# A change to a kernel

A Trainium2 kernel in Tile. Each change is traced through the code before it is run; then its result is given, and at the end why.

## The inputs

From the reference program:

~~~python
D_MODEL = 1024
BATCH = 1
SEQ = 1024
DEPTH = 1
CHUNK = 64
BAND_CHUNKS = 9
ATTN_HEADS = 8
HEAD_DIM = 64
ATTN_WIDTH = ATTN_HEADS * HEAD_DIM
POOL_WINDOWS = (2, 4, 8, 16)
POOL_GROUPS = len(POOL_WINDOWS)
POOL_WIDTH = D_MODEL // 2
POOL_GROUP_DIM = POOL_WIDTH // POOL_GROUPS
MAX_REL_DIST = 256
N_REL = 2 * MAX_REL_DIST + 1
D_FF = 2816
CONV_WIDTH = 3
N_BRANCH = 2
IN_WIDTH = 3 * ATTN_WIDTH + POOL_WIDTH + N_BRANCH * D_MODEL
EPS = 1e-6
kernel_name = "hybrid_chunk_attn_pool_sandwich"
_drawn_inputs = setup_inputs
def setup_inputs(seed: int = 0) -> dict:
    key = jax.random.key(seed)
    ks = jax.random.split(key, 20)
    f32 = jnp.float32
    def nrm(k, shape, s):
        return jax.random.normal(k, shape, f32) * s
    return {
        "x": jax.random.normal(ks[0], (BATCH, SEQ, D_MODEL), f32),
        "norm_mix_pre": 1.0 + nrm(ks[1], (DEPTH, D_MODEL), 0.05),
        "w_in": nrm(ks[2], (DEPTH, D_MODEL, IN_WIDTH), D_MODEL ** -0.5),
        "b_gate": nrm(ks[3], (DEPTH, N_BRANCH * D_MODEL), 0.01),
        "rel_bias": nrm(ks[4], (DEPTH, ATTN_HEADS, N_REL), 0.1),
        "w_attn_out": nrm(ks[5], (DEPTH, ATTN_WIDTH, D_MODEL), ATTN_WIDTH ** -0.5),
        "w_pool_group": nrm(ks[6], (DEPTH, POOL_GROUPS, POOL_GROUP_DIM, POOL_GROUP_DIM), POOL_GROUP_DIM ** -0.5),
        "pool_scale": 1.0 + nrm(ks[7], (DEPTH, POOL_WIDTH), 0.1),
        "w_pool_out": nrm(ks[8], (DEPTH, POOL_WIDTH, D_MODEL), POOL_WIDTH ** -0.5),
        "w_o": nrm(ks[9], (DEPTH, D_MODEL, D_MODEL), D_MODEL ** -0.5),
        "norm_mix_post": 1.0 + nrm(ks[10], (DEPTH, D_MODEL), 0.05),
        "norm_ffn_pre": 1.0 + nrm(ks[11], (DEPTH, D_MODEL), 0.05),
        "w_up": nrm(ks[12], (DEPTH, D_MODEL, 2 * D_FF), D_MODEL ** -0.5),
        "conv_w": nrm(ks[13], (DEPTH, CONV_WIDTH, 2 * D_FF), CONV_WIDTH ** -0.5),
        "conv_b": nrm(ks[14], (DEPTH, 2 * D_FF), 0.01),
        "w_down": nrm(ks[15], (DEPTH, D_FF, D_MODEL), D_FF ** -0.5),
        "norm_ffn_post": 1.0 + nrm(ks[16], (DEPTH, D_MODEL), 0.05),
    }
def setup_inputs(seed=0):
    import zlib
    import numpy as np
    out = dict(_drawn_inputs(seed))
    spreads = {}
    factors = {'b_gate': 8.0, 'rel_bias': 6.42, 'conv_b': 7.049}
    for name, (base, spread) in spreads.items():
        noise = np.random.default_rng([zlib.crc32(name.encode()), seed]).standard_normal(out[name].shape)
        drawn = base * np.exp(spread * noise) if base else spread * noise
        out[name] = __import__('jax').numpy.asarray(drawn.astype(out[name].dtype))
    for name, factor in factors.items():
        out[name] = (out[name] * factor).astype(out[name].dtype)
    return out
~~~

## The kernel

This version passes the check below. Parts that the changes do not touch are left out, as marked.

~~~python
from contextlib import ExitStack, nullcontext
import numpy as np
import concourse.bass as bass
import concourse.tile as tile
from concourse import mybir
from concourse._compat import with_exitstack
from concourse.masks import make_identity
F32 = mybir.dt.float32
F32R = mybir.dt.float32r
AF = mybir.ActivationFunctionType
ALU = mybir.AluOpType
PSUM = bass.MemoryType.PSUM
DRAM = bass.MemoryType.DRAM
P = 128
S = 1024
D = 1024
H = 8
DH = 64
DFF = 2816
NG = DFF // P
POOL_WINDOWS = (2, 4, 8, 16)
EPS = 1e-6
C_BGATE = 0
C_PSCALE = 16
C_CB = 20
C_CW = 64
C_INV = 196
NCOL = 212
IN_PAIRS = (
# ... lines 30 to 36 left out
def trunk(ctx, tc, xn, xt, w_first, w_in, cols, gain_pre, bias, w_ao, w_pg, w_po, w_o, gains, w_up, w_dn, out):
    nc = tc.nc
    A, V, G = nc.scalar, nc.vector, nc.gpsimd
    def pool(st, name, bufs, **kw):
        if kw.get("space") is not DRAM:
            kw["reuse_waits"] = "tile"
        return st.enter_context(tc.tile_pool(name=name, bufs=bufs, **kw))
    const = pool(ctx, "const", 1)
    rawp = pool(ctx, "rawp", 6)
    wsp = pool(ctx, "wsp", 4)
    dram = ctx.enter_context(tc.tile_pool(name="dram", bufs=1, space=DRAM))
    q_d = dram.tile([4, 2, P, S], F32, name="q_d")
    k_d = dram.tile([4, 2, P, S], F32, name="k_d")
    v_d = dram.tile([4, 2, P, 1024], F32, name="v_d")
    u_d = dram.tile([4, P, S], F32, name="u_d")
    sig_d = dram.tile([16, P, S], F32, name="sig_d")
    tb_d = dram.tile([8, P, S], F32, name="tb_d")
    x1_d = dram.tile([8, P, D], F32, name="x1_d")
    g_d = dram.tile([NG, P, S], F32, name="g_d")
    c1_d = dram.tile([16, P, 512], F32, name="c1_d")
    e_d = dram.tile([2, 3, P, 512], F32, name="e_d")
    cv = const.tile([P, NCOL], F32, name="cv")
    ident = const.tile([P, P], F32, name="ident")
    def raw_tile(name):
        return rawp.tile([P, 2048], F32, tag="raw", name=name)
    def split(hi, lo, src, eng=None):
        r = A.copy(hi, src)
        (eng or V).tensor_tensor(lo, src, hi.bitcast(F32), ALU.subtract)
        return r
    def mm3(ps, wh, wl, xh, xl, start, stop):
        n = len(wh)
        for i in range(n):
            for p, (a, b) in enumerate(((wh, xh), (wh, xl), (wl, xh))):
                nc.tensor.matmul(
                    ps, a[i], b[i],
                    start=start and i == 0 and p == 0,
                    stop=stop and i == n - 1 and p == 2,
                    skip_group_check=True,
                )
    casts = []
    def split_w(src, name, eng=None, place=None):
        if place is not None:
            wt = place()
            wh, wl = wt[:, 0], wt[:, 1]
        else:
            wh = wsp.tile([P, 4, P], F32R, tag="wh", name=f"wh_{name}")
            wl = wsp.tile([P, 4, P], F32R, tag="wl", name=f"wl_{name}")
        casts.append(split(wh, wl, src, eng))
        return wh, wl
    def half_product(raw, X, psp, name, t, tag, evict, ns=1, ws=None, place=None, eng=None):
        w = raw.rearrange("p (f q k c) -> p f q k c", f=2, q=2, k=4)
        acc = [psp.tile([P, 512], F32, tag=tag, name=f"{name}_{f}{t}") for f in range(2)]
        ws = {} if ws is None else ws
        for n in range(ns):
            c = slice(n * 512 // ns, (n + 1) * 512 // ns)
            for i in range(2):
                for f in range(2):
# ... lines 94 to 96 left out
                    th, tl = X[i, t]
                    mm3(acc[f][:, c], [wh[:, k] for k in range(4)], [wl[:, k] for k in range(4)],
                        [th[:, k, c] for k in range(4)], [tl[:, k, c] for k in range(4)], i == 0, i == 1)
        for f in range(2):
            evict(f, t, acc[f], None)
    def operands(tp, q, X=None):
        X = X or {}
        T = {f"B{i + 1}{j + 1}": x for (i, j), x in X.items()}
        def sp(name, src, tag=None, cols=False):
            tag = tag or name
            hi = tp.tile([P, 4, 512], F32R, tag=f"{tag}h", name=f"{name}h")
            lo = tp.tile([P, 4, 512], F32R, tag=f"{tag}l", name=f"{name}l")
            for c in range(2):
                s = (slice(None), slice(None), slice(256 * c, 256 * c + 256)) if cols else (
                    slice(None), slice(2 * c, 2 * c + 2))
                split(hi[s], lo[s], src[s], G if name in () else None)
            T[name] = (hi, lo)
            return hi, lo
        def sub(o, a, b, eng):
            for c in range(2):
                s = slice(2 * c, 2 * c + 2)
                eng.tensor_tensor(o[:, s], a[:, s], b[:, s], ALU.subtract)
        b11, b12, b21, b22 = q[0, 0], q[0, 1], q[1, 0], q[1, 1]
        def quadrant(i, j):
            X[i, j] = sp(f"B{i + 1}{j + 1}", q[i, j], "T4" if (i, j) == (0, 1) else None, True)
        def rest():
            sub(b11, b12, b11, V)
            sp("T1", b11)
            sub(b12, b22, b12, V)
            sub(b11, b22, b11, V)
            sp("T2", b11)
            sp("T3", b12)
            sub(b21, b21, b11, V)
            sp("T4", b21)
            return T
        return X, quadrant, rest
    class Pair:
        def __init__(self, raw, T, psp, tmp, name, evict, np_=6, eng=G):
            self.early, self.seed, self.eng, self.split, self.tags = False, False, eng, {}, "mm"
            self.weights(raw)
            self.T, self.psp, self.tmp, self.name, self.evict, self.np_ = T, psp, tmp, name, evict, np_
        def weights(self, raw):
            if raw is None:
                return
            w = raw.rearrange("p (f q k c) -> p f q k c", f=2, q=2, k=4)
            self.w11, self.w12, self.w21, self.w22 = w[:, 0, 0], w[:, 0, 1], w[:, 1, 0], w[:, 1, 1]
        def st(self, n):
            return self.tmp.tile([P, 4, P], F32, tag="S", name=f"{n}_{self.name}", bufs=4)
        def pt(self, n):
            return self.tmp.tile([P, 512], F32, tag="pp", name=f"{n}_{self.name}", bufs=self.np_)
        def bank(self, n):
            return self.psp.tile([P, 512], F32, tag=n, name=f"{n}_{self.name}")
        def prep(self, n, wsrc):
            self.split[n] = split_w(wsrc, f"{n}_{self.name}")
        def prod(self, ps, wsrc, tn, start, n):
            if n not in self.split:
                self.prep(n, wsrc)
            wh, wl = self.split.pop(n)
            th, tl = self.T[tn]
            mm3(ps, [wh[:, i] for i in range(4)], [wl[:, i] for i in range(4)],
                [th[:, i] for i in range(4)], [tl[:, i] for i in range(4)], start, True)
        def first(self):
            self.s1 = self.st("s1")
            self.eng.tensor_tensor(self.s1, self.w21, self.w22, ALU.add)
        def sums(self):
            self.s2, self.s4, self.s3 = self.st("s2"), self.st("s4"), self.st("s3")
            self.eng.tensor_tensor(self.s2, self.s1, self.w11, ALU.subtract)
            self.eng.tensor_tensor(self.s4, self.w12, self.s2, ALU.subtract)
            self.eng.tensor_tensor(self.s3, self.w11, self.w21, ALU.subtract)
        def p5(self):
            self.Y = self.bank("Y")
            self.c5 = self.pt("p5")
            self.prod(self.Y, self.s1, "T1", True, "5")
            if self.early and not self.seed:
                V.tensor_tensor(self.c5, self.Y, self.c1, ALU.add)
            else:
                A.copy(self.c5, self.Y)
        def begin(self, w, c1):
            self.early, self.c1 = True, c1
            if w is None:
                return
            w = w.rearrange("p (q k c) -> p q k c", q=2, k=4)
            self.w11, self.w12 = w[:, 0], w[:, 1]
        def p1(self):
            if self.early:
                self.X = self.bank(self.tags[0])
            else:
                self.X = self.bank("X")
                self.c1 = self.pt("p1")
            self.prod(self.X, self.w11, "B11", True, "1")
            A.copy(self.c1, self.X)
        def p2(self):
            Z = self.bank(self.tags[1] if self.early else "Z")
            self.prod(Z, self.w12, "B21", True, "2")
            self.evict(0, 0, Z, self.c1)
        def p6(self):
            self.u2 = self.pt("u2")
            if self.early:
                self.X = self.bank("X")
            if self.seed:
                A.copy(self.X, self.c1)
            self.prod(self.X, self.s2, "T2", self.early and not self.seed, "6")
            if self.early and not self.seed:
                V.tensor_tensor(self.u2, self.X, self.c1, ALU.add)
            else:
                A.copy(self.u2, self.X)
        def p3(self):
            self.prod(self.Y, self.s4, "B22", False, "3")
            self.evict(0, 1, self.Y, self.u2)
        def p7(self, last):
            self.prod(self.X, self.s3, "T3", False, "7")
            if last:
                self.c7 = self.pt("p7")
                A.copy(self.c7, self.X)
            self.evict(1, 1, self.X, self.c5)
        def p4(self, last):
            X, c = (self.bank("Z"), self.c7) if last else (self.X, self.c1 if self.early and not self.seed else None)
            self.prod(X, self.w22, "T4", last, "4")
            self.evict(1, 0, X, c)
    def run_pair(pair, after, hooks=(), begun=False):
        hooks = dict(hooks)
        def hook(n):
            if n in hooks:
                hooks[n]()
# ... lines 221 to 236 left out
    eps = const.tile([P, 1], F32, name="eps")
    G.memset(eps, EPS)
    def rstd_of(r, ssq, tmp, n, off=eps):
        v = tmp.tile([P, n], F32, tag="rs_v", name="rs_v")
        s = tmp.tile([P, n], F32, tag="rs_s", name="rs_s")
        a = tmp.tile([P, n], F32, tag="rs_a", name="rs_a")
# ... lines 243 to 246 left out
            V.scalar_tensor_tensor(a, r, r, v, ALU.mult, ALU.mult)
        else:
            V.tensor_tensor(a, r, r, ALU.mult)
            V.tensor_tensor(a, a, v, ALU.mult)
        V.tensor_scalar(a, a, -0.5, 1.5, ALU.mult, ALU.add)
        V.tensor_tensor(r, r, a, ALU.mult)
        return root
    def transpose_to(q, src, t, ps_tile, ev="AA"):
        js = slice((t % 4) * P, (t % 4) * P + P)
        for i in range(2):
            ps = ps_tile()
            for b in range(4):
                c = (4 * i + b) * P
                nc.tensor.transpose(ps[:, b * P:(b + 1) * P], src[:, c:c + P], ident)
            (A.copy if ev[i] == "A" else V.tensor_copy)(
                q[i, t // 4][:, :, js], ps.rearrange("p (k n) -> p k n", k=4))
    class Halves:
        def __init__(self, *parts):
            self.parts = parts
        def __getitem__(self, at):
            return self.parts[at[1] // 2][:, at[1] % 2]
    mx = [[], []]
    heads, last = {}, {}
    hdp = ExitStack()
    hd = pool(hdp, "heads", 1)
    def load_head(h):
        m, e = h // 2, h % 2
        qk = hd.tile([P, 2, S], F32R, tag=f"qk{e}", name=f"qk{h}")
        kl = hd.tile([P, S], F32R, tag=f"kl{e}", name=f"kl{h}")
        bt = hd.tile([P, 640], F32, tag=f"bt{e}", name=f"bt{h}")
        qs, kh = qk[:, 0], qk[:, 1]
        nc.sync.dma_start(qs.bitcast(F32), q_d[m].rearrange("i (r e) n -> (i r) e n", e=2)[:, e])
        ks = k_d[m].rearrange("i (r e) n -> (i r) e n", e=2)[:, e]
        nc.sync.dma_start(kh.bitcast(F32), ks)
        nc.sync.dma_start(kl[0:64].bitcast(F32), ks[64:128])
        nc.sync.dma_start(kl[64:128].bitcast(F32), ks[0:64])
        last["load"] = nc.sync.dma_start(bt, bias[h])
        heads[h] = qs, kh, kl, bt
    with ExitStack() as ph:
        Tp = pool(ph, "Tp1", 1)
        tmp = pool(ph, "tmp1", 2)
        psp = pool(ph, "ps1", 2, space=PSUM)
        raws = {}
        def load_win(pi):
            raws[pi] = raw_tile(f"win{pi}")
            nc.sync.dma_start(raws[pi], w_in[pi])
        def half_tile(name):
            return tmp.tile([P, 512], F32, tag="pp", bufs=6, name=name)
        def out_tile(f, dt=F32):
            return tmp.tile([P, 512], dt, tag="hl", name=f)
        def two(tag, name):
            return [Tp.tile([P, 4, 512], F32R, tag=tag + x, name=name + x) for x in "hl"]
        XR = [(hd.tile([P, 4, 512], F32R, tag=f"qk{i}", name=f"XRh{i}"),
               Halves(*[hd.tile([P, 2, 512], F32R, tag=f"{x}{i}", name=f"XRl{i}{x}") for x in ("kl", "bt")]))
              for i in range(2)]
        xts = []
        for n, tag in enumerate(("T1h", "T1l", "T2h", "T2l")):
            x2 = Tp.tile([P, 2, D], F32, tag=tag, name=f"x{n}")
            xts += [x2[:, 0], x2[:, 1]]
        sq = Tp.tile([P, D], F32, tag="B22h", name="sq")
        Tp.tile([P, D], F32, tag="B22l", name="b22l")
        wr = [raw_tile(f"wfirst{i}").rearrange("p (k n) -> p k n", k=4) for i in range(2)]
        q = {(i, j): raw_tile(f"xq{i}{j}").rearrange("p (k n) -> p k n", k=4)
             for j in range(2) for i in range(2)}
        for tag in "mYXZ":
            psp.tile([P, 512], F32, tag=tag, name=f"bank{tag}")
        gn = const.tile([P, 8], F32, name="gn")
        A.dma_start(gn, gain_pre)
        NP = len(IN_PAIRS)
        w12 = {}
        def load_w12(n):
            w12[n] = tmp.tile([P, 1024], F32, tag="o", bufs=4, name=f"w12_{n}")
            nc.sync.dma_start(w12[n], w_in[n][:, :1024])
        for c in (slice(0, 1), slice(1, 2), slice(2, 4)):
            nc.sync.dma_start(q[0, 0][:, c], xt[0, 0][:, c])
            nc.sync.dma_start(wr[0][:, c], w_first[0][:, c])
        for c in (slice(0, 2), slice(2, 4)):
            nc.sync.dma_start(q[1, 0][:, c], xt[1, 0][:, c])
            nc.sync.dma_start(wr[1][:, c], w_first[1][:, c])
        load_w12(4)
        for n in range(4):
            nc.sync.dma_start(xts[n], xn[n])
        nc.sync.dma_start(cv, cols)
        load_w12(5)
        nc.sync.dma_start(q[0, 1], xt[0, 1])
        load_w12(6)
        for n in range(4, 8):
            nc.sync.dma_start(xts[n], xn[n])
        load_w12(7)
        nc.sync.dma_start(q[1, 1], xt[1, 1])
        warm = const.tile([P, 1], F32, name="warm")
        G.memset(warm, 1.0)
        A.activation(warm, warm, AF.Sqrt)
        make_identity(nc, ident)
        def gain(i, k):
            return gn[:, 4 * i + k:4 * i + k + 1]
        def split_raw(i, k):
            hi, lo = XR[i]
            A.activation(hi[:, k], q[i, 0][:, k], AF.Identity, scale=gain(i, k))
            V.scalar_tensor_tensor(lo[:, k], q[i, 0][:, k], gain(i, k), hi[:, k].bitcast(F32),
                                   ALU.mult, ALU.subtract)
        def products(acc, i, k):
            place = None if i else lambda: Tp.tile([P, 2, 4, P], F32R, tag=("T3h", "T3l", "T4h", "T4l")[k], name="w0s")
            wh, wl = split_w(wr[i][:, k].rearrange("p (b c) -> p b c", b=4), f"first{i}{k}", None, place)
            th, tl = XR[i]
            for p, (w, x) in enumerate(((wh, th), (wh, tl), (wl, th))):
                for b in range(4):
                    nc.tensor.matmul(acc[b], w[:, b], x[:, k], start=k == p == 0,
                                     stop=k == 3 and p == 2, skip_group_check=True)
        ssq = tmp.tile([P, 8], F32, tag="ssq", name="ssq", bufs=1)
        rst = tmp.tile([P, 8], F32, tag="rst", name="rst", bufs=1)
        Rb = {}
        def scales(j):
            s = slice(4 * j, 4 * j + 4)
            for t in range(4 * j, 4 * j + 4):
                A.activation(sq, xts[t], AF.Square, accum_out=ssq[:, t:t + 1])
            return rstd_of(rst[:, s], ssq[:, s], tmp, 4)
        def spread(j):
            bc = tmp.tile([P, 4, P], F32, tag="S", name=f"bc{j}", bufs=4)
            V.tensor_copy(bc, rst[:, 4 * j:4 * j + 4].unsqueeze(2).to_broadcast([P, 4, P]))
            ps = psp.tile([P, 512], F32, tag="mX"[j == 0], name=f"rps{j}")
            for t in range(4):
                nc.tensor.transpose(ps[:, t * P:(t + 1) * P], bc[:, t], ident)
            Rb[j] = out_tile(f"R{j}") if j else tmp.tile([P, 512], F32, name="R0", bufs=1)
            A.copy(Rb[j], ps)
        def normalise(i, j):
            for k in range(4):
                x = q[i, j][:, k]
                V.scalar_tensor_tensor(x, x, gain(i, k), Rb[j], ALU.mult, ALU.mult)
        T = {"B11": XR[0], "B21": XR[1]}
        def operand(name, src):
            hi, lo = T[name] = two(name, name)
            for c in range(2):
                s = slice(2 * c, 2 * c + 2)
                split(hi[:, s], lo[:, s], src[:, s])
        def sub(o, a, b):
            for c in range(2):
                s = slice(2 * c, 2 * c + 2)
                V.tensor_tensor(o[:, s], a[:, s], b[:, s], ALU.subtract)
        def store_split(dst, src, eng, scale=None):
            d = tmp.tile([P, 2, 512], F32R, tag="o", bufs=4, name="hl")
            hi, lo = d[:, 0], d[:, 1]
            if scale is None:
                split(hi, lo, src)
            else:
                A.activation(hi, src, AF.Copy, scale=scale)
                V.scalar_tensor_tensor(lo, src, scale, hi.bitcast(F32), ALU.mult, ALU.subtract)
            eng.dma_start(dst.rearrange("a p n -> p a n"), d.bitcast(F32))
        vds = []
        def put(fb, f, t, d, src):
# ... lines 397 to 411 left out
        def evict_in(fb):
            def evict(f, t, ps, add):
                d = half_tile(f"d{fb[f]}_{t}")
                if add is not None:
                    V.tensor_tensor(d, ps, add, ALU.add)
                elif fb[f] < 16:
                    A.copy(d, ps)
                if (f, t, fb) == (1, 1, IN_PAIRS[-4]):
                    A.activation(warm, d[:, :1], AF.Exp, scale=0.0)
                put(fb, f, t, d, ps if add is None else d)
            return evict
        def values():
            for b, t, d in vds:
                pv = psp.tile([P, 512], F32, tag="m", name="vps")
                for i in range(4):
                    nc.tensor.transpose(pv[:, i * P:(i + 1) * P], d[:, i * P:(i + 1) * P], ident)
                pv = pv.rearrange("p (k h d) -> p k h d", k=4, h=2)
                vt = tmp.tile([P, 4, 2, 2, DH], F32R, tag="o", bufs=4, name="vt")
                split(vt[:, :, :, 0, :], vt[:, :, :, 1, :], pv)
                nc.sync.dma_start(v_d[b - 8, t], vt.bitcast(F32).rearrange("p k h a d -> p (k h a d)"))
            vds.clear()
        def pooled_load(m):
            u = tmp.tile([P, S], F32, tag="o", name=f"u{m}", bufs=4)
            nc.sync.dma_start(u, u_d[m])
            return u
        def pooled_path(m, u):
            w = POOL_WINDOWS[m]
            src = u
            step = 1
            while step < w:
                dst = tmp.tile([P, S], F32, tag="o", bufs=4, name=f"pl{m}_{step}")
                V.tensor_copy(dst[:, :step], src[:, :step])
                V.tensor_tensor(dst[:, step:], src[:, step:], src[:, :S - step], ALU.add)
                src = dst
                step *= 2
            e = w - 1
            V.tensor_tensor(src[:, :e], src[:, :e], cv[:, C_INV:C_INV + e], ALU.mult)
            V.tensor_tensor(src[:, :e], src[:, :e], u[:, :e], ALU.subtract)
            V.scalar_tensor_tensor(src[:, e:], src[:, e:], 1.0 / w, u[:, e:], ALU.mult, ALU.subtract)
            hi = tmp.tile([P, S], F32R, tag="o", bufs=4, name=f"pdh{m}")
            lo = tmp.tile([P, S], F32R, tag="o", bufs=4, name=f"pdl{m}")
            split(hi, lo, src)
            return m, hi, lo
        def pooled_out(m, hi, lo):
            wg = tmp.tile([P, P], F32, tag="S", bufs=4, name=f"wg{m}")
            nc.sync.dma_start(wg, w_pg[m])
            wgh = out_tile(f"wgh{m}", F32R)[:, :P]
            wgl = out_tile(f"wgl{m}", F32R)[:, :P]
            split(wgh, wgl, wg)
            for j in range(2):
                s = slice(512 * j, 512 * j + 512)
                ps = psp.tile([P, 512], F32, tag="m", name=f"mxp{m}")
                mm3(ps, [wgh], [wgl], [hi[:, s]], [lo[:, s]], True, True)
                mo = half_tile(f"mo{m}")
                A.activation(mo, ps, AF.Identity, scale=cv[:, C_PSCALE + m:C_PSCALE + m + 1])
                split(*(mx[x][m // 2][:, m % 2, s] for x in range(2)), mo)
        first_yb = []
        def split_yb(m):
            wr = tmp.tile([P, 4, P], F32, tag="S", name=f"wr_yb{m}", bufs=4)
            (G if m else nc.sync).dma_start(wr, w_po[m])
            first_yb.append(split_w(wr, f"yb{m}", V))
        pairs = []
        def begin(n):
            p = Pair(None, T, psp, tmp, f"i{n}", None, 6, V if n < 3 else G)
            p.begin(w12.get(n), half_tile(f"c1_{n}"))
            p.seed = True
            p.tags = ("XY", "YZ", "XZ", "Ym")[n - 4 if n < 6 else 2 + n % 2]
            def evict(f, t, ps, add):
                d = half_tile(f"d{IN_PAIRS[n][0]}_0")
                V.tensor_tensor(d, ps, add, ALU.add)
                V.tensor_tensor(d, d, Rb[0], ALU.mult)
                put(IN_PAIRS[n], 0, 0, d, d)
            p.evict = evict
            pairs.append(p)
            return p
        def keep_p1(n):
            A.dma_start(c1_d[n], pairs[n].c1)
        def turn(n):
            p = pairs[n]
            p.weights(raws[n])
            p.c1 = tmp.tile([P, 512], F32, tag="c1", name=f"c1b_{n}", bufs=1)
            nc.sync.dma_start(p.c1, c1_d[n])
            V.tensor_tensor(p.c1, p.c1, Rb[0], ALU.mult)
            p.evict = evict_in(IN_PAIRS[n])
            return p
        acc = [[psp.tile([P, 512], F32, tag=tag, name=f"first{i}{b}") for b, tag in enumerate(t)]
               for i, t in enumerate(("XXYY", "ZZmm"))]
        with tc.manual_schedule(engines={nc.scalar.engine}):
            for i in range(2):
                for k in range(4):
                    split_raw(i, k)
                    products(acc[i], i, k)
            for n in range(4):
                A.copy(begin(n).c1, acc[0][n])
            begin(4)
            pairs[4].prep("1", pairs[4].w11)
            pairs[4].prep("2", pairs[4].w12)
            for n in range(4):
                keep_p1(n)
            scales(0)
        pairs[4].p1()
        keep_p1(4)
        spread(0)
        pairs[4].p2()
        for n in range(4):
            pairs[n].evict(0, 0, acc[1][n], pairs[n].c1)
        load_win(0)
        load_win(1)
        extra = {
            5: (lambda: normalise(0, 0), lambda: scales(1)),
            6: (lambda: spread(1), lambda: normalise(0, 1)),
            7: (lambda: sub(q[0, 0], q[0, 1], q[0, 0]),),
            8: (lambda: operand("T1", q[0, 0]), lambda: normalise(1, 1)),
            9: (lambda: sub(q[0, 0], q[1, 1], q[0, 0]),),
            10: (lambda: operand("T2", q[0, 0]),),
            11: (lambda: operand("B22", q[1, 1]),),
            12: (lambda: normalise(1, 0), lambda: sub(q[0, 1], q[1, 1], q[0, 1])),
            13: (lambda: operand("T3", q[0, 1]),),
            14: (lambda: sub(q[1, 0], q[1, 0], q[0, 0]),),
        }
        for n in range(5, NP):
            if n + 3 < NP:
                load_w12(n + 3)
            p = begin(n)
            with tc.high_priority():
                p.prep("1", p.w11)
            p.p1()
            keep_p1(n)
            with tc.high_priority():
                p.prep("2", p.w12)
            p.p2()
            values()
            for x in extra.get(n, ()):
                x()
        values()
        pair, nxt, third = turn(0), turn(1), pairs[2]
        pair.first()
        pair.sums()
        with tc.high_priority():
            pair.prep("5", pair.s1)
            pair.prep("6", pair.s2)
        pair.p5()
        nxt.first()
        with tc.high_priority():
            nxt.prep("5", nxt.s1)
        pair.prep("3", pair.s4)
        nxt.p5()
        pair.prep("7", pair.s3)
        pair.p6()
        nxt.sums()
        pair.p3()
        operand("T4", q[1, 0])
        nxt.p6()
        nxt.prep("3", nxt.s4)
        nxt.p3()
        pair.p7(False)
        load_win(2)
        load_win(3)
        turn(2)
        third.first()
        nxt.p7(False)
        third.sums()
        pair.p4(False)
        third.p5()
        nxt.p4(False)
        pair, pd = third, None
        for pi in range(2, NP):
            fb = IN_PAIRS[pi]
            for n in (pi + 1, pi + 2):
                if n < NP and n not in raws and (pi < 9 or n == pi + 1):
                    load_win(n)
            if pi in (7, 11):
                for x in range(2):
                    mx[x].append(rawp.tile([P, 2, S], F32R, tag="raw", name=f"mx{x}{pi}"))
            m = {6: 0, 8: 1, 10: 2, 12: 3}.get(pi)
            u = None if m is None else pooled_load(m)
            after = turn(pi + 1) if pi + 1 < NP else None
            run_pair(pair, after,
                     {"p6": lambda: split_yb(0), "p7": lambda: split_yb(1)} if after is None else (), True)
            pair = after
            values()
            if pd is not None:
                pooled_out(*pd)
            pd = None if u is None else pooled_path(m, u)
        load_head(0)
        load_head(1)
    atp = ExitStack()
    ap_ = pool(atp, "atp", 1, side="right")
    ath = ap_.tile([P, 4, S], F32R, name="ath")
    atl = ap_.tile([P, 4, S], F32R, name="atl")
    wrp = pool(atp, "wrp", 2, side="right")
    def load_block(wsrc, m, name):
        wr = wrp.tile([P, 4, P], F32, tag="wr", name=f"wr_{name}{m}")
        nc.sync.dma_start(wr, wsrc[m])
        return wr
    def out_block(wr, m, xh, xl, ps_tile, name, eng=None):
        wh, wl = split_w(wr, f"{name}{m}", eng)
        r = []
        for j in range(2):
            s = slice(512 * j, 512 * j + 512)
            ps = ps_tile(s)
            mm3(ps, [wh[:, i] for i in range(4)], [wl[:, i] for i in range(4)],
                [xh[:, i, s] for i in range(4)], [xl[:, i, s] for i in range(4)], True, True)
            r.append((s, ps))
        return r
    yas = {}
    def load_ya(m):
        st = wrp.tile([P, 2, S], F32, tag="ya", name=f"ya{m}", bufs=3)
        nc.sync.dma_start(st[:, 0], sig_d[m])
        nc.sync.dma_start(st[:, 1], tb_d[m])
        yas[m] = st[:, 0], st[:, 1], load_block(w_ao, m, "ya")
    with ExitStack() as ph:
# ... lines 624 to 628 left out
        psf.tile([P, 512], F32, tag="f", name="bankf")
        def load_pair(m):
            vv = rawp.tile([P, 8, 2, 2, DH], F32R, tag="raw", name=f"vv{m}")
            nc.sync.dma_start(vv.bitcast(F32).rearrange("p (t k) h a d -> p t (k h a d)", t=2),
                              v_d[m].rearrange("t p n -> p t n"))
            vvs[m] = vv
        def load_wy(m):
            wys[m] = atn.tile([P, 4, P], F32, tag="wy", name=f"wr_yb{m}")
            nc.sync.dma_start(wys[m], w_po[m])
        def load_yb(m):
            if 2 < m < 8:
                load_wy(m)
            sg = atn.tile([P, S], F32, tag="sg", name=f"sgb{m}")
            nc.sync.dma_start(sg, sig_d[8 + m])
            ybs[m] = sg
        def scores(h, J):
            qs, kh, kl, bt = heads[h]
            pes = []
            for a in range(2):
# ... lines 648 to 650 left out
                pst = psS.tile([P, 1024], F32, tag="s", name="pst")
# ... lines 652 to 667 left out
                sm = atn.tile([P, 640], F32, tag="sm", name="sm", bufs=3)
                so = sm.rearrange("p (c n) -> p c n", c=2) if n == 640 else sm[:, :n]
                st = atn.tile([P, 4], F32, tag="st", name="st", bufs=6)
                V.tensor_tensor_reduce(so, sv, bv, -1.0, 3e38, ALU.add, ALU.min, st[:, 0:1])
                pe = atn.tile([P, 640], F32, tag="pe", name="pe", bufs=6)
# ... lines 673 to 678 left out
        def transposed(J, pes):
# ... lines 680 to 689 left out
            for runs in banks:
                tp = psT.tile([P, 512], F32, tag="t", name="tp")
# ... lines 692 to 706 left out
        def values_of(h, J):
            m, e = h // 2, h % 2
            vv = vvs[m]
            if J % 2 == 0:
                avs[h] = psf.tile([P, 512], F32, tag="f", name="f")
# ... lines 712 to 724 left out
            sm2 = atn.tile([P, 512], F32, tag="sm2", name="sm2")
# ... lines 726 to 729 left out
        def yb_units():
            for m in range(8):
                sg = ybs[m]
                wh, wl = first_yb[m] if m < 2 else split_w(wys[m], f"yb{m}", V)
                for j in range(2):
                    s = slice(512 * j, 512 * j + 512)
                    ps = psf.tile([P, 512], F32, tag="f" if m == 0 and j else "yb", name="ybp")
                    for i in (0, 2):
# ... lines 738 to 747 left out
                        yield
        with tc.high_priority():
            load_yb(0)
            pend = {0: scores(0, 0)}
# ... lines 752 to 754 left out
        PT = []
        for i in range(2):
            pth = atn.tile([P, 6, 256], F32R, name=f"pth{i}", bufs=1)
            ptl = atn.tile([P, 6, 256], F32R, name=f"ptl{i}", bufs=1)
# ... lines 759 to 763 left out
        NU = [2, 2, 0, 1, 0, 1, 1, 2] + [0, 1, 1, 2] * 5 + [0, 1, 1, 1, 1, 1]
        steps = [(h, J) for h in range(H) for J in range(4)]
        for i in range(len(steps) + 2):
            if 0 < i < len(steps):
                h, J = steps[i]
                if J == 0 and 0 < h < 7:
                    load_head(h + 1)
                    if h % 2:
                        with tc.issue_after(last["load"].ins):
                            load_pair(h // 2 + 1)
                pend[i] = scores(h, J)
            if i == 1:
                with tc.issue_after(last["pst"].ins):
                    for _ in range(NU[i]):
                        next(units)
            if 1 <= i <= len(steps):
                transposed(steps[i - 1][1], pend.pop(i - 1))
            if i == 0:
                with tc.issue_after(last["pst"].ins):
                    for _ in range(NU[i]):
                        next(units)
# ... lines 785 to 798 left out
    mix = [[[(mp if j else home).tile([P, 4, 512], F32R, tag=f"m{i + 1}{x}", name=f"mix{j}{i}{x}")
# ... lines 800 to 802 left out
    def load_wo(k2):
        raw = raw_tile(f"wo{k2}")
        nc.sync.dma_start(raw.rearrange("p (k n) -> p k n", k=2),
                          w_o[2 * k2:2 * k2 + 2].rearrange("k p n -> p k n"))
        return raw
    def split_wo(raw, wop, eng=None):
        for k in range(2):
            hi = wop.tile([P, D], F32R, tag="woh", name="woh")
            lo = wop.tile([P, D], F32R, tag="wol", name="wol")
            split(hi, lo, raw[:, k * D:(k + 1) * D], eng)
            wo.append((hi, lo))
    with ExitStack() as ph:
        psy = pool(ph, "psy", 2, space=PSUM)
        wraw = []
        for m in range(8):
# ... lines 818 to 822 left out
            y = psy.tile([P, S], F32, tag="y", name="y")
            out_block(wr, m, ath, atl, lambda s: y[:, s], "ya", G if m else V)
            for s in (slice(0, S),) if m < 7 else (slice(0, 512), slice(512, S)):
                V.tensor_tensor(sg[:, s], y[:, s], sg[:, s], ALU.mult)
# ... lines 827 to 838 left out
    def load_wup(g):
        raws[g] = raw_tile(f"wup{g}")
        nc.sync.dma_start(raws[g], w_up[g])
# ... lines 842 to 845 left out
    with ExitStack() as ph:
# ... lines 847 to 849 left out
        gp = tmp.tile([P, D], F32, name="gp", bufs=1)
        gf = tmp.tile([P, D], F32, name="gf", bufs=1)
# ... lines 852 to 854 left out
        def load_x(t):
            xts[t] = tmp.tile([P, D], F32, tag="xt", name=f"xt{t}", bufs=3)
            nc.sync.dma_start(xts[t], xn[t])
        pss = []
        def norms(t, xt, ps):
            st = tmp.tile([P, 4], F32, tag="st4", name=f"st{t}")
            x1 = tmp.tile([P, D], F32, tag="x1", name=f"x1_{t}", bufs=1)
            tg = tmp.tile([P, D], F32, tag="tg", name=f"tg{t}", bufs=1)
            A.activation(x1, ps, AF.Square, accum_out=st[:, 0:1])
            V.tensor_tensor(tg, ps, gp, ALU.mult)
            rstd_of(st[:, 1:2], st[:, 0:1], tmp, 1)
            V.scalar_tensor_tensor(x1, tg, st[:, 1:2], xt, ALU.mult, ALU.add)
            (nc.sync if t < 7 else G).dma_start(x1_d[t], x1)
            A.activation(xt, x1, AF.Square, accum_out=st[:, 2:3])
            V.tensor_tensor(tg, x1, gf, ALU.mult)
            rstd_of(st[:, 3:4], st[:, 2:3], tmp, 1)
            V.tensor_scalar(xt, tg, st[:, 3:4], None, ALU.mult)
        def turn(t):
            transpose_to(q, xts[t], t, lambda: pst4.tile([P, 512], F32, tag="tp4", name="tp4"))
        X = {}
        def first(i):
            hi = home.tile([P, 4, 512], F32R, tag=f"m{i + 1}h", name=f"B{i + 1}1h")
            lo = home.tile([P, 4, 512], F32R, tag=f"m{i + 1}l", name=f"B{i + 1}1l")
            for c in range(4):
                split(hi[:, c], lo[:, c], q[i, 0][:, c])
            X[i, 0] = (hi, lo)
# ... lines 881 to 884 left out
        for t in range(8):
            if 0 < t < 7:
                load_x(t + 1)
            xt = xts[t]
            ps = psw.tile([P, D], F32, tag="wo", name=f"wops{t}")
            mh, ml = mix[t // 4]
# ... lines 891 to 903 left out
            pss.append(ps)
        with tc.high_priority():
            norms(7, xts[7], pss[7])
        turn(6)
        ups = [Pair(raws[g], Tu, psu, None, f"u{g}", None, 4, V) for g in range(2)]
        Tu["B11"], Tu["B21"] = X[0, 0], X[1, 0]
        for n, w, b in (("1", ups[0].w11, "B11"), ("2", ups[0].w12, "B21")):
            acc0.append(ups[0].bank("m"))
            ups[0].prod(acc0[-1], w, b, True, n)
        turn(7)
    mixp.close()
    KH = NG // 2
    CH = (range(0, 4), range(4, 8), range(8, KH))
# ... lines 917 to 931 left out
    def split_a(src, n):
        hi, lo = split_w(src.rearrange("p (k c) -> p k c", k=4), n)
        return hi.rearrange("p k c -> p (k c)"), lo.rearrange("p k c -> p (k c)")
    with ExitStack() as ph:
        tmp = pool(ph, "tmp5", 2)
        Tp = pool(ph, "Tp5", 1)
        psp = pool(ph, "ps5", 2, space=PSUM)
        hus, hcs, added = {}, {}, {}
        def new_hu(g):
            hus[g] = [tmp.tile([P, S], F32, tag="hu", name=f"hu{g}_{f}", bufs=4) for f in range(2)]
        def evict_up(g):
            def evict(f, t, ps, add):
                if g not in hus:
                    new_hu(g)
                d = hus[g][f][:, 512 * t:512 + 512 * t]
                with tc.high_priority() if (f, t) == (1, 1) else nullcontext():
                    if add is None:
                        A.copy(d, ps)
                    else:
                        added[f, t] = V.tensor_tensor(d, ps, add, ALU.add)
            return evict
        def pair_up(g):
            return Pair(raws[g], Tu, psp, tmp, f"u{g}", evict_up(g), 4, V if g == 5 else G)
        def operand(name, src):
            hi, lo = Tu[name] = [Tp.tile([P, 4, 512], F32R, tag=name + x, name=name + x) for x in "hl"]
            for c in range(2):
                s = slice(2 * c, 2 * c + 2)
                split(hi[:, s], lo[:, s], src[:, s])
        def sub(o, a, b):
            for c in range(2):
                s = slice(2 * c, 2 * c + 2)
                V.tensor_tensor(o[:, s], a[:, s], b[:, s], ALU.subtract)
        def ahead(g):
            p = Pair(None, Tu, psu, tmp, f"u{g}", None, 4)
            w = Tp.tile([P, 1024], F32, tag=("T3h", "T3l", "T4h")[g - 2], name=f"w12_{g}")
            nc.sync.dma_start(w, w_up[g][:, :1024])
            p.begin(w, p.pt("p1"))
            def evict(f, t, ps, add):
                d = p.pt("p2")
                V.tensor_tensor(d, ps, add, ALU.add)
                nc.sync.dma_start(e_d[0, g - 2], d)
            def first():
                p.p1()
                nc.sync.dma_start(e_d[1, g - 2], p.c1)
            def prep(n):
                with tc.high_priority():
                    p.prep(n, p.w11 if n == "1" else p.w12)
            p.evict, p.first_product, p.early_prep, p.seed = evict, first, prep, True
            return p
        def turn_of(p, g):
            new_hu(g)
            nc.sync.dma_start(hus[g][0][:, :512], e_d[0, g - 2])
            p.evict = evict_up(g)
        def conv(g, f):
            b = g + NG * f
            hu = hus[g][f]
            c = hcs[g, f] = tmp.tile([P, S], F32, tag="hc", name=f"hc{g}_{f}", bufs=3)
            A.activation(c, hu, AF.Identity, scale=cv[:, C_CW + 88 + b:C_CW + 89 + b],
                         bias=cv[:, C_CB + b:C_CB + b + 1])
            for i in range(2):
                n = 2 - i
                w = C_CW + 44 * i + b
                V.scalar_tensor_tensor(c[:, n:], hu[:, :S - n], cv[:, w:w + 1], c[:, n:],
                                       ALU.mult, ALU.add)
        def gate(g):
            val, gt = hcs[g, 0], hcs[g, 1]
            A.activation(gt, gt, AF.Gelu_apprx_tanh)
            V.tensor_tensor(val, val, gt, ALU.mult)
            (G if g >= NG - 2 else nc.sync).dma_start(g_d[g], val)
        seq = [0, 1, 5, 2, 6, 3, 7, 4] + list(range(8, NG))
        for at, g in enumerate(seq):
# ... lines 1003 to 1010 left out
            if g == 0:
                new_hu(0)
                new_hu(1)
                for i, p in enumerate(ups):
                    p.early, p.tmp, p.c1, p.evict = True, tmp, hus[i][1][:, :512], evict_up(i)
                p0, p1 = ups
                A.copy(p0.c1, acc0[0])
                p0.evict(0, 0, acc0[1], p0.c1)
                es = {g: ahead(g) for g in (2, 3, 4)}
                e2, e3, e4 = es[2], es[3], es[4]
                p1.prep("1", p1.w11)
                p1.prep("2", p1.w12)
                p1.p1()
                e2.early_prep("1")
                ready = casts[-1].ins
                p1.p2()
                e2.early_prep("2")
                sub(q[0, 0], q[0, 1], q[0, 0])
                e2.first_product()
                e3.early_prep("1")
                with tc.issue_after(ready):
                    operand("T1", q[0, 0])
                e2.p2()
                e3.early_prep("2")
                p0.first()
                sub(q[0, 0], q[1, 1], q[0, 0])
                e3.first_product()
                e4.early_prep("1")
# ... lines 1039 to 1053 left out
                p1.prep("5", p1.s1)
                sub(q[0, 1], q[1, 1], q[0, 1])
                p0.p3()
                p0.prep("7", p0.s3)
# ... lines 1058 to 1061 left out
                p1.p6()
                sub(q[1, 0], q[1, 0], q[0, 0])
                p1.prep("3", p1.s4)
                p1.p3()
# ... lines 1066 to 1070 left out
                for i, p in enumerate((e2, e3, e4)):
                    p.c1 = c1s[:, i]
                pair = pair_up(5)
                pair.first()
# ... lines 1075 to 1081 left out
            elif g != 1:
# ... lines 1083 to 1093 left out
                def early(at=at, prev=prev):
                    if at == 2:
                        gate(0)
                        conv(prev, 0)
                    conv(prev, 1)
                def late(at=at, g=g, pair=pair):
                    with tc.issue_after(added[1, 1].ins) if at < 5 else nullcontext():
                        conv(g, 0)
                run_pair(pair, after, {"p1": early, "p6": lambda prev=prev: gate(prev), "p7": late}, begun)
                pair = after
            if g == NG - 1:
                with tc.high_priority():
                    pre = [(split_a(blk["a11"][k], f"p1a{k}"), split_a(blk["b11"][k], f"p1b{k}")) for k in range(2)]
                conv(g, 1)
                gate(g)
    upp.close()
    with ExitStack() as ph:
# ... lines 1111 to 1113 left out
        def place(shape, dt, tag, name=None):
            return dn.tile(shape, dt, tag=tag, name=name or tag)
# ... lines 1116 to 1119 left out
        for n in ("b11_2", "b21_0", "a12_0", "a12_1", "b21_1", "b21_2", "a21_0", "b22_0", "b12_0", "a12_2",
                  "a21_1", "b22_1", "b12_1", "a21_2", "b22_2", "b12_2", "a22_0", "a22_1", "a22_2"):
            load_chunk(n[:3], int(n[-1]), places.get(n))
        a11, a12, a21, a22 = (blk[n] for n in ("a11", "a12", "a21", "a22"))
        b11, b12, b21, b22 = (blk[n] for n in ("b11", "b12", "b21", "b22"))
        p1 = dn.tile([P, 4, 512], F32, name="p1")
        p7 = dn.tile([P, 4, 512], F32, name="p7")
        X = [psd.tile([P, 512], F32, name=f"X{t}") for t in range(4)]
        Y = [psd.tile([P, 512], F32, name=f"Y{t}") for t in range(4)]
        def split_b(src, n):
            hi = ring.tile([P, 512], F32R, tag="bh", name=f"bh_{n}")
            lo = ring.tile([P, 512], F32R, tag="bl", name=f"bl_{n}")
            split(hi, lo, src)
            return hi, lo
        def prod_t(ps, t, oa, ob, start, stop):
            tk = slice(t * P, t * P + P)
            mm3(ps[t], [o[0][:, tk] for o in oa], [o[1][:, tk] for o in oa],
                [o[0] for o in ob], [o[1] for o in ob], start, stop)
        def prod(ps, a, b, n, start, sums=(), ks=range(KH)):
            for k in ks:
                for eng, o, x, y, op in sums:
                    eng.tensor_tensor(o[k], x[k], y[k], op)
                with tc.high_priority() if k < 2 and n != "p1" else nullcontext():
                    oa, ob = split_a(a[k], f"{n}a{k}"), split_b(b[k], f"{n}b{k}")
                for t in range(4):
                    prod_t(ps, t, [oa], [ob], start and k == 0, k == KH - 1)
        SUB, ADD = ALU.subtract, ALU.add
        with tc.high_priority():
            for k in range(2):
                for t in range(4):
# ... lines 1150 to 1193 left out
        def stat(tt, c, src):
            if tt not in st:
                st[tt] = ring.tile([P, 4], F32, tag="st6", name=f"st6_{tt}", bufs=8)
            A.activation(sq, src, AF.Square, accum_out=st[tt][:, c:c + 1])
            if c == 0:
                V.tensor_scalar(st[tt][:, 2:3], st[tt][:, 0:1], 1.0 / D, EPS, ALU.mult, ALU.add)
        def finish(tt, o):
            s = st[tt]
            rstd_of(s[:, 3:4], s[:, 1:2], ring, 1, s[:, 2:3])
            for c in range(2):
                V.scalar_tensor_tensor(o[c], o[c], s[:, 3:4], x1s[tt][:, h[c]], ALU.mult, ALU.add)
                nc.sync.dma_start(out[tt][:, h[c]], o[c])
# ... lines 1206 to 1222 left out
def _layout(inp):
# ... lines 1224 to 1226 left out
    r["xn"] = x.reshape(8, P, D)
    r["xt"] = x.reshape(2, 512, 2, 4, P).transpose(2, 0, 4, 3, 1)
    def pairs(w, pr):
        nb = w.shape[1] // P
        w = w.reshape(2, 4, P, nb, P)
        w = w[:, :, :, np.array(pr)]
        return w.transpose(3, 2, 4, 0, 1, 5).reshape(len(pr), P, 2048)
# ... lines 1234 to 1236 left out
    r["w_first"] = w_in.reshape(2, 4, P, -1, P)[:, :, :, np.array(IN_PAIRS[:4])[:, 0]].transpose(
        0, 2, 1, 3, 4).reshape(2, P, 4, 512)
    r["w_in"] = pairs(w_in, IN_PAIRS)
    inv = np.broadcast_to((1.0 / np.arange(1, 17)).astype(np.float32)[:, None], (16, P))
    cw = a["conv_w"][0].reshape(3 * 44, P)
# ... lines 1242 to 1248 left out
    def blocks(w):
        return w.reshape(4, P, 8, P).transpose(2, 1, 0, 3)
# ... lines 1251 to 1254 left out
    r["gains"] = np.concatenate([a["norm_mix_pre"], a["norm_mix_post"], a["norm_ffn_pre"], a["norm_ffn_post"]], 0)
    r["w_up"] = pairs(a["w_up"][0], [(i, NG + i) for i in range(NG)])
    r["w_dn"] = a["w_down"][0].reshape(NG, P, D)
    return {k: np.ascontiguousarray(v) for k, v in r.items()}
def kernel(**inputs):
# ... lines 1260 to 1263 left out
    for name, a in _layout(inputs).items():
        arrays[f"in_{name}"] = a
        args.append(nc.dram_tensor(f"in_{name}", a.shape, mybir.dt.from_np(a.dtype),
                                   kind="ExternalInput").ap())
    args.append(nc.dram_tensor("out_0_dram", (8, P, D), F32, kind="ExternalOutput").ap())
    with tile.TileContext(nc) as tc:
        trunk(tc, *args)
    r = run_bass_kernel_spmd(nc, [arrays], core_ids=[0])
    return r.results[0]["out_0_dram"].reshape(1, S, D)
~~~

## The check

Each version is built for the chip and then run in the instruction-level simulator with its race detector on. The run must end, and the outputs must be finite and agree with the reference within bounds. A version can fail by a data race, a semaphore race, a deadlock, NaN or inf, wrong values, a read of memory that it has not written, or a refusal by the build. The simulator fills memory that was never written with NaN and refuses most reads of bytes that still belong to an earlier tile. Tile gives a tile its slot at its first write; tiles of one tag take their slots in the order in which the code first writes them, while other ready work may be reordered; a deadlock over slots is found when the kernel is built.

## Change 1, to the kernel above

~~~diff
--- before.py
+++ after.py
@@ -304,7 +304,7 @@
             x2 = Tp.tile([P, 2, D], F32, tag=tag, name=f"x{n}")
             xts += [x2[:, 0], x2[:, 1]]
         sq = Tp.tile([P, D], F32, tag="B22h", name="sq")
-        Tp.tile([P, D], F32, tag="B22l", name="b22l")
+        c1_4 = Tp.tile([P, 4, 512], F32, tag="B22l", name="c1_4")
         wr = [raw_tile(f"wfirst{i}").rearrange("p (k n) -> p k n", k=4) for i in range(2)]
         q = {(i, j): raw_tile(f"xq{i}{j}").rearrange("p (k n) -> p k n", k=4)
              for j in range(2) for i in range(2)}
@@ -328,12 +328,11 @@
             nc.sync.dma_start(xts[n], xn[n])
         nc.sync.dma_start(cv, cols)
         load_w12(5)
-        nc.sync.dma_start(q[0, 1], xt[0, 1])
-        load_w12(6)
         for n in range(4, 8):
             nc.sync.dma_start(xts[n], xn[n])
+        load_w12(6)
         load_w12(7)
-        nc.sync.dma_start(q[1, 1], xt[1, 1])
+        nc.sync.dma_start(q[0, 1], xt[0, 1])
         warm = const.tile([P, 1], F32, name="warm")
         G.memset(warm, 1.0)
         A.activation(warm, warm, AF.Sqrt)
@@ -473,9 +472,9 @@
         pairs = []
         def begin(n):
             p = Pair(None, T, psp, tmp, f"i{n}", None, 6, V if n < 3 else G)
-            p.begin(w12.get(n), half_tile(f"c1_{n}"))
+            p.begin(w12.get(n), half_tile(f"c1_{n}") if n > 3 else c1_4[:, n])
             p.seed = True
-            p.tags = ("XY", "YZ", "XZ", "Ym")[n - 4 if n < 6 else 2 + n % 2]
+            p.tags = ("XY", "YX", "ZY", "Xm")[n - 4 if n < 6 else 2 + n % 2]
             def evict(f, t, ps, add):
                 d = half_tile(f"d{IN_PAIRS[n][0]}_0")
                 V.tensor_tensor(d, ps, add, ALU.add)
@@ -513,25 +512,29 @@
         keep_p1(4)
         spread(0)
         pairs[4].p2()
-        for n in range(4):
-            pairs[n].evict(0, 0, acc[1][n], pairs[n].c1)
-        load_win(0)
-        load_win(1)
+        def first_results():
+            for n in range(4):
+                pairs[n].evict(0, 0, acc[1][n], pairs[n].c1)
+        def roots():
+            with tc.issue_after(scales(1).ins):
+                first_results()
         extra = {
-            5: (lambda: normalise(0, 0), lambda: scales(1)),
+            5: (roots, lambda: normalise(0, 0)),
             6: (lambda: spread(1), lambda: normalise(0, 1)),
             7: (lambda: sub(q[0, 0], q[0, 1], q[0, 0]),),
             8: (lambda: operand("T1", q[0, 0]), lambda: normalise(1, 1)),
             9: (lambda: sub(q[0, 0], q[1, 1], q[0, 0]),),
             10: (lambda: operand("T2", q[0, 0]),),
             11: (lambda: operand("B22", q[1, 1]),),
-            12: (lambda: normalise(1, 0), lambda: sub(q[0, 1], q[1, 1], q[0, 1])),
+            12: (lambda: load_win(0), lambda: load_win(1), lambda: normalise(1, 0), lambda: sub(q[0, 1], q[1, 1], q[0, 1])),
             13: (lambda: operand("T3", q[0, 1]),),
             14: (lambda: sub(q[1, 0], q[1, 0], q[0, 0]),),
         }
         for n in range(5, NP):
             if n + 3 < NP:
                 load_w12(n + 3)
+            if n == 6:
+                nc.sync.dma_start(q[1, 1], xt[1, 1])
             p = begin(n)
             with tc.high_priority():
                 p.prep("1", p.w11)
@@ -540,7 +543,8 @@
             with tc.high_priority():
                 p.prep("2", p.w12)
             p.p2()
-            values()
+            if n == 8:
+                values()
             for x in extra.get(n, ()):
                 x()
         values()
~~~

### Trace

1. The diff, hunk by hunk.
 - The unwritten `b22l` reservation in `Tp` tag `B22l` becomes `c1_4`, [P,4,512] F32.
 - On the sync queue, `xts[4..7]` move ahead of `load_w12(6)` and `q[0,1]`, and the `q[1,1]` load leaves this place.
 - `begin(n)` for n of 0 to 3 takes `c1_4[:, n]` instead of a `pp` half tile. Bank tags become "XY", "YX", "ZY", "Xm".
 - The evictions of `acc[1]` move into `first_results`, run by `roots` at n=5 under `issue_after(scales(1).ins)`.
 - `load_win(0)` and `load_win(1)` move to n=12, the `q[1,1]` load to n=6, and `values()` runs only at n=8 and after the loop.

2. Space and shape of `c1_4`: 4*512*4 = 8192 bytes per partition. The later tile of tag `B22l`, `operand("B22", ...)` through `two`, is [P,4,512] F32R, also 8192 bytes. A slot is sized to the largest tile of its tag, so nothing grows. `c1_4[:, 3]` is [P,512], matching `acc[0][3]`. ScalarE writes it from PSUM, VectorE reads it as the SBUF input beside one PSUM input, and a DMA stores it. Each use is legal.

3. Do all reads of `c1_4` have a writer, and do they end before B22 needs the slot? `A.copy(begin(n).c1, acc[0][n])` writes slices 0 to 3. Readers are `keep_p1(n)` and `V.tensor_tensor(d, ps, add, ...)` in `first_results`, traced at n=5. `operand("B22", q[1, 1])` is traced at n=11. The release of `c1_4` depends on all its accessors, including the A-queue stores, and none of them depends on B22. `turn(n)` later replaces `p.c1` with a reload from `c1_d`. The slot changes hands without a cycle. The string `c1_4` also names a half tile at n=4, but in another pool and tag, and the Python variable is not rebound. The kernel repeats names such as "hl" and "vt" too.

4. PSUM banks: `psp` has bufs=2 for each of m, Y, X and Z, so all eight banks are in use. `acc[0]` holds X,X,Y,Y and `acc[1]` holds Z,Z,m,m. The latter now stays live until n=5. Does anything before `first_results` ask for Z or m?
 - n=4: p1 takes X and p2 takes Y; `spread(0)` takes `"mX"[True]` = X.
 - n=5: "YX", so p1 takes Y and p2 takes X.
 - The old "YZ" for n=5 would have asked for Z behind a later eviction; the new tags remove that.
 - X is released by the copies of `acc[0][0]`, `acc[0][1]`, of the n=4 product and of `rps0`; Y by the copies of `acc[0][2]`, `acc[0][3]` and the n=4 add.
 - `values()` no longer runs at n=5, where it would have come before `roots`.

5. After n=5: n=6 is "ZY" and takes Z after `acc[1][0]` is evicted; `spread(1)` at n=6 takes m after `acc[1][2]` is evicted. n=7 is "Xm", n=8 "ZY", n=15 "Xm". Each p1 bank ends with `A.copy(self.c1, self.X)` and each p2 bank with the add in `evict`. Neither needs a later bank. At the end `pair.p5()` takes Y and `p6` takes X, both tags being released by then.

6. Could `issue_after(scales(1).ins)` close a cycle? `scales` returns `rstd_of(...)`, which ends in `return root`. The assignment of `root` lies in left-out lines 243 to 246, so its engine is not shown and is not guessed. Whichever instruction it is, its inputs include `ssq` for t=4..7, from `xts[4..7]`. Those loads are queued before the loop; the two-row tiles have their own slots `T2h` and `T2l`. `scales(1)` is traced before `first_results`, and reads no `acc[1]`, no `c1_4` and no put result. The added edges therefore run from later work to earlier work only.

7. Tag `o`, bufs=4, is shared by `w12` and the stores. Upfront, w12_4 to w12_7 fill four slots. Pair 4's two preps release one; any `o` tile of its put uses it. Then w12_8 at n=5 takes it. The four are now 5, 6, 7 and 8. The preps for 5 release w12_5. Next comes w12_9 at n=6. In the middle, n=8: w12_9, 10 and 11 are held, and w12_8 is released by the preps before `values()` writes `vt`. At n=12, w12_15 is the last load. One slot is free at each need. The body of `put` is left out in part, but `store_split` allocates a single `o` tile.

8. Delaying `values()` keeps `d` tiles in tag `pp`, bufs=6. Could that exhaust it? `IN_PAIRS` and `put` are left out; `v_d[b - 8, t]` with four entries shows four value blocks. Before the turns every put is f=0, t=0, so at most four `d` tiles are waiting. Each later n needs `c1_n` and `d_n`: 4+2 = 6. Then `c1_n` is released by its add and its `keep_p1` store, and an ordinary `d_n` by its put. Moving c1_0 to c1_3 out of `pp` also frees four places at the start. The printed lines give no seventh simultaneous tile. Value tiles created after n=8, if any, meet the `values()` after the loop, before `turn(0)`, and the same bound applies.

9. Raw slots: wfirst0, wfirst1 and four `xq` tiles make six. First writes stay in order: q[0,0], q[1,0], q[0,1], q[1,1], then win0 and win1. The `q[1,1]` load at n=6 precedes `normalise(1, 1)` at n=8 and the sub at n=9. `q[0,1]` loads before the loop and is first read by `normalise(0, 1)` at n=6. The wins take the `wr` slots, whose last readers are the `split_w` calls in `products`. `load_win` at n=12 precedes `turn(0)`, so `raws[0]` and `raws[1]` exist; the later `n not in raws` test is unaffected.

10. Values: `first_results` uses `Rb[0]`, written by `spread(0)` in its own bufs=1 tile, and no later code writes it. `evict` closes over the parameter n of `begin`, so each keeps its own pair. `normalise(0, 0)` changes `q[0,0]` after `split_raw` has read it. At n=8, `values()` precedes `operand("T1")`, which overwrites `T1h` and `T1l`: the `xts[0..3]` there were last read in `scales(0)`. `T2h` and `T2l` change at n=10, after `scales(1)`. `sq` in `B22h` likewise ends at n=5. The arithmetic on the data is unchanged.

11. Weighing: no printed line gives a fault. The riskiest new access is the late read of `acc[1]` and `c1_4` at n=5. The bank tags "XY" and "YX" keep Z and m untouched until then, and `operand("B22", ...)` at n=11 closes it on the SBUF side. What remains is slot pressure in `pp` from the held value tiles and the unseen `root`. The forecast is that the version passes.

Verdict before the run: it passes the check (chance of passing: 84 in 100).

### Result

The version passed the check.

## Why change 1 passed

A near version deadlocked:

~~~text
DeadlockException: Deadlock detected!
Tile Z_i5_402 (needed by I-403, InstMatmult from kernel.py::70) is waiting for a slot of tag 'Z' of pool 'ps1' (bufs=2); all of that tag's slots are held by first10_157, first11_158.
Tile rps1_502 (needed by I-503, InstMatmult from kernel.py::368) is waiting for a slot of tag 'm' of pool 'ps1' (bufs=2); all of that tag's slots are held by first12_159, first13_160.
Tile wh_1_i9_632 (needed by I-634, InstTensorCopy from kernel.py::63) is waiting for a slot of tag 'wh' of pool 'wsp' (bufs=4); all of that tag's slots are held by wh_2_i5_398, wh_2_i6_480, wh_2_i7_535, wh_2_i8_579.
[cut]
~~~

From that version to this one:

~~~diff
--- before.py
+++ after.py
@@ -475,5 +475,5 @@
             p.begin(w12.get(n), half_tile(f"c1_{n}") if n > 3 else c1_4[:, n])
             p.seed = True
-            p.tags = ("XY", "YZ", "XZ", "Ym")[n - 4 if n < 6 else 2 + n % 2]
+            p.tags = ("XY", "YX", "ZY", "Xm")[n - 4 if n < 6 else 2 + n % 2]
             def evict(f, t, ps, add):
                 d = half_tile(f"d{IN_PAIRS[n][0]}_0")
~~~

All eight banks of `ps1` are spoken for: `acc[1]` keeps both Z slots and both m slots until `first_results()` runs. That call is traced at n=5, after `p.p2()`. Before it, the printed tags ask only for X and Y: "XY" for n=4, X for `spread(0)`, and "YX" for n=5. Those slots are freed by copies and adds that need nothing from `acc[1]`. Z is first asked for at n=6, and m by `spread(1)` at n=6, both behind the evictions.

The near version gave n=5 "YZ". Its message says `Z_i5_402` waits while `first10_157` and `first11_158` hold both Z slots. Their only evictions come later in the code. The closing link is likely tag `pp`: the n=5 `evict` writes its half tile before those of `first_results()`, tiles of one tag are first written in code order, and that tile needs the Z result. So neither can go first. The message does not print this link. `rps1_502`, waiting on m, and `wh_1_i9_632`, waiting behind `wh_2_i5_398` to `wh_2_i8_579`, fit as consequences.

The deciding rule, inferred from the statement of slot order in the check and from the message: a slot must not be asked for ahead of the eviction that frees it when that eviction is itself ordered behind the result of the request. Without such an order, ready work may be moved ahead. In the starting kernel the evictions stood before the loop, so "YZ" was safe there.

On a chip. No chip run of this version is shown, and a pass in the simulator leaves that open.

The trace in hindsight. The forecast was right. Step 4 decided it: it listed which banks stay live, ran n=4 and n=5 by hand, and noted that "YZ" would ask for Z ahead of the eviction. That is the near version's first message line. Step 5 placed the first Z and the `spread(1)` m after the evictions. No step that bears on the result is found false. One remark in step 7 is: it says that the body of `put` is left out in part, but no line of that body is printed.

Step 4 did not name the likely link through the order of tag `pp`. Step 6 left open the engine of `root`, step 7 the body of `put`, and step 8 rested on left-out `IN_PAIRS` and `put` for its count of 4+2 = 6 half tiles. The pass settles that none of these deadlocks this build; it does not confirm the counts.

To carry over. When evictions of PSUM tiles are moved later, list the bank tags they keep held, and check every product traced before the new place for a request of those tags. Also check whether its output tile shares an ordered tag with the moved evictions.
